# Copying the second half of the stacked K operand by DMA on the sync queue, with that queue now following the shared schedule

A Trainium2 kernel in raw Bass, reviewed for correctness before it was run.

## The reference

~~~python
import math
import jax, jax.numpy as jnp
from jax import lax
import numpy as np
D_MODEL = 1024
BATCH = 1
SEQ = 1024
DEPTH = 1
CHUNK = 64
HEAD_DIM = 64
RMS_EPS = 1e-6
NEG_INF = -1e30
A_HEADS = 8
A_KV_HEADS = 2
A_GROUP = A_HEADS // A_KV_HEADS
A_WINDOW = 128
A_WIN_CHUNKS = A_WINDOW // CHUNK
A_WIDTH = A_HEADS * HEAD_DIM
B_HEADS = 4
B_VDIM = 2 * HEAD_DIM
B_WIDTH = B_HEADS * B_VDIM
B_QBLOCK = 128
MIX_WIDTH = A_WIDTH + B_WIDTH
A_Q_COLS = A_HEADS * HEAD_DIM
A_K_COLS = A_KV_HEADS * HEAD_DIM
A_V_COLS = A_KV_HEADS * HEAD_DIM
A_G_COLS = A_WIDTH
B_Q_COLS = B_HEADS * 2 * HEAD_DIM
B_K_COLS = B_HEADS * 2 * HEAD_DIM
B_V_COLS = B_WIDTH
B_G_COLS = B_WIDTH
IN_WIDTH = A_Q_COLS + A_K_COLS + A_V_COLS + A_G_COLS + B_Q_COLS + B_K_COLS + B_V_COLS + B_G_COLS
kernel_name = "hybrid_swa_sink_diffattn_alibi_sandwich"
def rmsnorm(x, g):
    xf = x.astype(jnp.float32)
    y = xf * lax.rsqrt(jnp.mean(xf * xf, axis=-1, keepdims=True) + RMS_EPS)
    return (y * g.astype(jnp.float32)).astype(x.dtype)
def alibi_slopes(n):
    return jnp.asarray(np.array([2.0 ** (-8.0 * (i + 1) / n) for i in range(n)], dtype=np.float32))
def split_projection(p):
    sizes = [A_Q_COLS, A_K_COLS, A_V_COLS, A_G_COLS, B_Q_COLS, B_K_COLS, B_V_COLS, B_G_COLS]
    offs = [0]
    for s in sizes:
        offs.append(offs[-1] + s)
    return [p[..., offs[i]:offs[i + 1]] for i in range(len(sizes))]
def sliding_window_sink_attention(q, k, v, sinks):
    bsz, t, _, _ = q.shape
    nc = t // CHUNK
    span = A_WIN_CHUNKS * CHUNK
    qb = q.reshape(bsz, nc, CHUNK, A_KV_HEADS, A_GROUP, HEAD_DIM)
    def band(a):
        ac = a.reshape(bsz, nc, CHUNK, A_KV_HEADS, HEAD_DIM)
        ap = jnp.pad(ac, ((0, 0), (A_WIN_CHUNKS - 1, 0), (0, 0), (0, 0), (0, 0)))
        return jnp.concatenate([ap[:, j:j + nc] for j in range(A_WIN_CHUNKS)], axis=2)
    kb, vb = band(k), band(v)
    scale = 1.0 / math.sqrt(HEAD_DIM)
    s = jnp.einsum('bcqkgd,bcskd->bckgqs', qb, kb).astype(jnp.float32) * scale
    chunk_idx = jnp.arange(nc)
    q_pos = chunk_idx[:, None] * CHUNK + jnp.arange(CHUNK)[None, :]
    k_pos = (chunk_idx[:, None] - (A_WIN_CHUNKS - 1)) * CHUNK + jnp.arange(span)[None, :]
    dist = jnp.abs(q_pos[:, :, None] - k_pos[:, None, :]).astype(jnp.float32)
    slopes = alibi_slopes(A_HEADS).reshape(A_KV_HEADS, A_GROUP)
    bias = -slopes[None, :, :, None, None] * dist[:, None, None, :, :]
    valid = (k_pos >= 0)[:, None, None, None, :]
    s = jnp.where(valid[None], s + bias[None], NEG_INF)
    sink = sinks.astype(jnp.float32).reshape(A_KV_HEADS, A_GROUP)[None, None, :, :, None, None]
    sink = jnp.broadcast_to(sink, s.shape[:-1] + (1,))
    p = jax.nn.softmax(jnp.concatenate([s, sink], axis=-1), axis=-1)[..., :-1]
    o = jnp.einsum('bckgqs,bcskd->bcqkgd', p.astype(v.dtype), vb)
    return o.reshape(bsz, t, A_WIDTH)
def differential_attention(q, k, v, lam, lambda_init, subln_g):
    bsz, t = q.shape[0], q.shape[1]
    scale = 1.0 / math.sqrt(HEAD_DIM)
    slopes = alibi_slopes(B_HEADS)
    outs = []
    for i in range(t // B_QBLOCK):
        q0, kl = i * B_QBLOCK, (i + 1) * B_QBLOCK
        qs = q[:, q0:q0 + B_QBLOCK]
        ks, vs = k[:, :kl], v[:, :kl]
        s = jnp.einsum('bqhnd,bshnd->bhnqs', qs, ks).astype(jnp.float32) * scale
        q_pos = q0 + jnp.arange(B_QBLOCK)
        k_pos = jnp.arange(kl)
        dist = jnp.abs(q_pos[:, None] - k_pos[None, :]).astype(jnp.float32)
        allowed = (k_pos[None, :] // CHUNK) <= (q_pos[:, None] // CHUNK)
        s = jnp.where(allowed[None, None, None], s - slopes[None, :, None, None, None] * dist[None, None, None], NEG_INF)
        p = jax.nn.softmax(s, axis=-1)
        attn = p[:, :, 0] - lam * p[:, :, 1]
        outs.append(jnp.einsum('bhqs,bshe->bqhe', attn.astype(v.dtype), vs))
    o = jnp.concatenate(outs, axis=1)
    o = rmsnorm(o, subln_g) * (1.0 - lambda_init)
    return o.reshape(bsz, t, B_WIDTH).astype(v.dtype)
def hybrid_layer(x, layer, w_in, w_out, pre_g, post_g, sinks, lq1, lk1, lq2, lk2, subln_g):
    bsz, t, _ = x.shape
    h = rmsnorm(x, pre_g)
    p = jnp.einsum('btd,de->bte', h, w_in)
    aq, ak, av, ag, bq, bk, bv, bg = split_projection(p)
    ya = sliding_window_sink_attention(
        aq.reshape(bsz, t, A_HEADS, HEAD_DIM),
        ak.reshape(bsz, t, A_KV_HEADS, HEAD_DIM),
        av.reshape(bsz, t, A_KV_HEADS, HEAD_DIM), sinks)
    ya = ya * jax.nn.silu(ag)
    lambda_init = 0.8 - 0.6 * math.exp(-0.3 * layer)
    lam = (jnp.exp(jnp.sum(lq1.astype(jnp.float32) * lk1.astype(jnp.float32)))
           - jnp.exp(jnp.sum(lq2.astype(jnp.float32) * lk2.astype(jnp.float32))) + lambda_init)
    yb = differential_attention(
        bq.reshape(bsz, t, B_HEADS, 2, HEAD_DIM),
        bk.reshape(bsz, t, B_HEADS, 2, HEAD_DIM),
        bv.reshape(bsz, t, B_HEADS, B_VDIM), lam, lambda_init, subln_g)
    yb = yb * jax.nn.silu(bg)
    y = jnp.einsum('bte,ed->btd', jnp.concatenate([ya, yb], axis=-1), w_out)
    return x + rmsnorm(y, post_g)
def setup_inputs(seed: int = 0) -> dict:
    key = jax.random.key(seed)
    ks = jax.random.split(key, 12)
    f32 = jnp.float32
    return {
        "x": jax.random.normal(ks[0], (BATCH, SEQ, D_MODEL), f32),
        "w_in": jax.random.normal(ks[1], (DEPTH, D_MODEL, IN_WIDTH), f32) * D_MODEL ** -0.5,
        "w_out": jax.random.normal(ks[2], (DEPTH, MIX_WIDTH, D_MODEL), f32) * MIX_WIDTH ** -0.5,
        "pre_norm_g": 1.0 + 0.05 * jax.random.normal(ks[3], (DEPTH, D_MODEL), f32),
        "post_norm_g": 1.0 + 0.05 * jax.random.normal(ks[4], (DEPTH, D_MODEL), f32),
        "sinks": 0.5 * jax.random.normal(ks[5], (DEPTH, A_HEADS), f32),
        "lambda_q1": 0.1 * jax.random.normal(ks[6], (DEPTH, HEAD_DIM), f32),
        "lambda_k1": 0.1 * jax.random.normal(ks[7], (DEPTH, HEAD_DIM), f32),
        "lambda_q2": 0.1 * jax.random.normal(ks[8], (DEPTH, HEAD_DIM), f32),
        "lambda_k2": 0.1 * jax.random.normal(ks[9], (DEPTH, HEAD_DIM), f32),
        "subln_g": 1.0 + 0.05 * jax.random.normal(ks[10], (DEPTH, B_VDIM), f32),
    }
def reference(x, w_in, w_out, pre_norm_g, post_norm_g, sinks, lambda_q1, lambda_k1, lambda_q2, lambda_k2, subln_g):
    for layer in range(DEPTH):
        x = hybrid_layer(x, layer, w_in[layer], w_out[layer], pre_norm_g[layer], post_norm_g[layer],
                         sinks[layer], lambda_q1[layer], lambda_k1[layer], lambda_q2[layer],
                         lambda_k2[layer], subln_g[layer])
    return x
_drawn_inputs = setup_inputs
def setup_inputs(seed=0):
    import zlib
    import numpy as np
    out = dict(_drawn_inputs(seed))
    spreads = {}
    factors = {'sinks': 8.0, 'lambda_q1': 3.073, 'lambda_k2': 8.0}
    for name, (base, spread) in spreads.items():
        noise = np.random.default_rng([zlib.crc32(name.encode()), seed]).standard_normal(out[name].shape)
        drawn = base * np.exp(spread * noise) if base else spread * noise
        out[name] = __import__('jax').numpy.asarray(drawn.astype(out[name].dtype))
    for name, factor in factors.items():
        out[name] = (out[name] * factor).astype(out[name].dtype)
    return out
~~~

## The kernel before

This version passed the check below.

Parts that the change does not touch are left out, as marked.

~~~python
import math
import concourse.bass as bass
from concourse import mybir
P = 128
SEQ, D_MODEL = 1024, 1024
CHUNK, HEAD_DIM = 64, 64
EPS = 1e-6
MASKED = -1e30
A_HEADS, A_KV = 8, 2
A_PAIRS = A_HEADS // A_KV
A_WIDTH = A_HEADS * HEAD_DIM
B_HEADS, B_WIDTH = 4, 512
TILES = SEQ // P
KT = D_MODEL // P
CHUNKS = SEQ // CHUNK
STEPS_A = CHUNKS // 2
HALF = 512
LAMBDA_INIT = 0.8 - 0.6 * math.exp(-0.3 * 0)
SCALE = 1.0 / math.sqrt(HEAD_DIM)
AQ, AK = 0, A_WIDTH
AV = AK + A_KV * HEAD_DIM
AG = AV + A_KV * HEAD_DIM
BQ = AG + A_WIDTH
BK = BQ + B_WIDTH
BV = BK + B_WIDTH
BG = BV + B_WIDTH
V_WIDTH = B_WIDTH + A_KV * HEAD_DIM
VG = V_WIDTH // 2
UNITS = [("qB", 0), ("kB", 0), ("qB", 1), ("kA", 0), ("kB", 1), ("qB", 2), ("qA", 0), ("kB", 2),
         ("qA", 1), ("qA", 2), ("qA", 3), ("qB", 3), ("kB", 3), ("gB", 0), ("gB", 1), ("gB", 2),
         ("gA", 0), ("gA", 1), ("gA", 2), ("gA", 3), ("gB", 3)]
NU = len(UNITS)
GATES = [n for n, (kind, _) in enumerate(UNITS) if kind in ("gA", "gB")]
PLAIN = [n for n, (kind, _) in enumerate(UNITS) if kind in ("qA", "kA")]
STACKED = [n for n, (kind, _) in enumerate(UNITS) if kind in ("qB", "kB")]
B_ORDER = [0, 2, 1, 3]
PASSES = 3
LOWS = 4
PIECES = 6
KP = KT * PASSES // PIECES
RAW, SPLIT = 2, 3
WARM_UP = 8
K_MAJOR = 7
V_BANKS = 4
HIGH_AGAIN = [[], [], [], [0, 1], [2, 3], [4], [5, 6], [7]]
Y_PARTS = 3
OUT_FROM = 2 * PIECES * (NU - 2) + PIECES
FIRST_PIECES = 24
B_UNITS = B_HEADS * TILES
PIECES_BESIDE = ([9, 4, 3, 4, 4, 5, 3, 7] + [5, 5, 2, 3, 6, 5, 2, 8] + [5, 5, 3, 4, 3, 5, 3, 6]
                 + [6, 6, 6, 6, 6, 5, 5, 5]
                 + [4, 7, 7, 6, 3, 6, 5, 5] + [6, 1, 5])
SCORES_FIRST = {1, 2, 3, 10, 11, 17, 18, 37}
PIECE_BETWEEN = {16, 36, 37}
OUT_EVERY = 2
# ... lines 56 to 59 left out
def make_schedule():
# ... lines 61 to 95 left out
    for slot in range(len(order) + 3):
# ... lines 97 to 163 left out
        take(max(0, count))
    last = (NU - 1) * 2 * PIECES
    outs = list(range(KT))
    while at < len(pieces):
        take(1)
        vector_parts()
        if outs and at >= OUT_FROM and at % OUT_EVERY == 0:
            steps.append(("split_out", outs.pop(0)))
        if at == last + PIECES + 1:
            steps += [("y_split", 0), ("y_split", 1)]
    steps += [("split_out", k) for k in outs]
# ... lines 175 to 179 left out
SCHEDULE = make_schedule()
def hybrid_layer(nc, x, xT, w_in, w_out, g_columns, post_norm_g, sinks, lambda_q1, lambda_k1,
                 lambda_q2, lambda_k2, subln_g, out):
    F32, F32R = mybir.dt.float32, mybir.dt.float32r
    ALU, ACT = mybir.AluOpType, mybir.ActivationFunctionType
    base = (nc.sbuf_base + 31) // 32 * 32
    KB = 1024
    def place(name, at_kb, shape, dtype=F32):
        return nc.alloc_sbuf_tensor_at(name, shape, dtype, offset=base + int(at_kb * KB))
    hT_hi = place("hT_hi", 0, [P, KT, SEQ], F32R)
    hT_lo = place("hT_lo", 32, [P, KT, SEQ], F32R)
    w_raw = place("w_raw", 64, [P, RAW, KT, P])
    w_hi = place("w_hi", 72, [P, SPLIT, KT, P], F32R)
    w_lo = place("w_lo", 84, [P, SPLIT, KT, P], F32R)
    v_sb = place("v_sb", 96, [P, TILES, V_WIDTH])
    v_shift = place("v_shift", 116, [P, TILES, P])
    k_stack = place("k_stack", 120, [P, 2, 2, SEQ], F32R)
    k_hi, k_lo = k_stack[:, 0], k_stack[:, 1]
    kT_A = place("kT_A", 136, [P, CHUNK + SEQ])
    weights_0 = place("weights_0", 140.25, [P, 2, SEQ])
    weights_1 = place("weights_1", 148.25, [P, SEQ])
    weightsT = place("weightsT", 152.25, [P, TILES, P])
    a_weights = [place("a_weights0", 148.25, [P, 2, A_PAIRS, P]), place("a_weights1", 144.25, [P, 2, A_PAIRS, P])]
    a_weightsT = place("a_weightsT", 152.25, [P, 2, A_PAIRS, P])
    q_places = [164.25, 168.25, 172.25, 176.25, 156.25, 160.25]
    q_stack = [[place(f"q_stack{h}{m}", q_places[b], [P, SEQ], F32R) for m, b in enumerate(pair)]
               for h, pair in enumerate([(0, 1), (2, 3), (1, 4), (3, 5)])]
    out_B = place("out_B", 164.25, [P, B_HEADS, SEQ])
    qT_A = place("qT_A", 180.25, [P, 2, CHUNKS, 2, CHUNK])
    dist_b = place("dist_b", 196.25, [P, SEQ])
    dist_a = place("dist_a", 200.25, [P, 2, P])
    ident = place("ident", 201.25, [P, P])
    on_b = place("on_b", 201.75, [P, 4, P])
    gate = place("gate", 203.75, [P, HALF])
    junk = place("junk", 205.75, [P, P])
    small = place("small", 206.25, [P, 392])
    x_all = place("x_all", 120, [P, KT, SEQ])
    wv_hi = place("wv_hi", 152, [P, 2, KT, VG], F32R)
    wv_lo = place("wv_lo", 172, [P, 2, KT, VG], F32R)
    wv_raw = place("wv_raw", 72, [P, 2, KT, VG])
    squared = [place("squared0", 92, [P, SEQ]), place("squared1", 192, [P, SEQ])]
    diagonals = place("diagonals", 92, [P, SEQ])
    square_sum = place("square_sum", 201.75, [P, SEQ])
    lam_in = place("lam_in", 118, [P, 4, HEAD_DIM])
    ones = place("ones", 119.5, [P, P])
    wo_hi = place("wo_hi", 96, [P, KT, D_MODEL], F32R)
# ... lines 226 to 266 left out
    scores = nc.alloc_psum_tensor("scores", [P, 2048], F32)
    proj = nc.alloc_psum_tensor("proj", [P, 2, HALF], F32)
    banks = nc.alloc_psum_tensor("banks", [P, 1024], F32)
# ... lines 270 to 273 left out
    def sem(name):
        return nc.alloc_semaphore(name)
# ... lines 276 to 301 left out
    scale_spread = sem("scale_spread")
    x_normed = sem("x_normed")
    h_hi_ready = sem("h_hi_ready")
    h_lo_ready = sem("h_lo_ready")
    h_hi_again = sem("h_hi_again")
    h_lo_again = sem("h_lo_again")
    wv_hi_ready = sem("wv_hi_ready")
    wv_lo_ready = sem("wv_lo_ready")
    wv_hi_late = sem("wv_hi_late")
    wv_lo_late = sem("wv_lo_late")
    v_projected = sem("v_projected")
    v_stored = sem("v_stored")
    w_hi_ready = sem("w_hi_ready")
    w_lo_ready = sem("w_lo_ready")
    projected = sem("projected")
    plain_stored = sem("plain_stored")
    stack_hi = sem("stack_hi")
    stack_lo = sem("stack_lo")
    tanh_done = sem("tanh_done")
    gate_done = sem("gate_done")
    gated = sem("gated")
    b_scored = sem("b_scored")
    b_biased = sem("b_biased")
    b_exped = sem("b_exped")
    b_inverted = sem("b_inverted")
    b_ratio = sem("b_ratio")
    b_mixed = sem("b_mixed")
    b_valued = sem("b_valued")
    b_squared = sem("b_squared")
    b_meaned = sem("b_meaned")
    b_rooted = sem("b_rooted")
    b_scaled = sem("b_scaled")
    turned_full = sem("turned_full")
    turned_read = sem("turned_read")
    mixed_read = sem("mixed_read")
    a_scored = sem("a_scored")
    a_biased = sem("a_biased")
# ... lines 339 to 362 left out
    def y_parts(t, to):
        tokens = slice(P * t, P * t + P)
        a_parts = [(to[:, 2 * r:2 * r + 2, tokens].rearrange("p s (c q) -> p s c q", q=CHUNK),
                    qT_A[:, r, 2 * t:2 * t + 2].rearrange("p c s q -> p s c q")) for r in range(2)]
        return a_parts + [(to[:, A_PAIRS:KT, tokens], out_B[:, :, tokens])]
    def token_parts(k):
        return [slice(0, HALF), slice(HALF, SEQ)] if k < 2 else [slice(0, SEQ)]
    def part_count(k, part=None):
        before = sum(len(token_parts(m)) for m in range(k))
        return before + (len(token_parts(k)) if part is None else part + 1)
    def v_bank(n):
        if n < 4:
            return scores[:, HALF * n:HALF * n + VG]
        if n < 6:
            return proj[:, n - 4, 0:VG]
        if n < TILES:
            return (mixed if n < K_MAJOR else turned)[:, 0:VG]
        bank = n % V_BANKS
        return scores[:, HALF * bank:HALF * bank + VG]
    def wait_v_bank(engine, n):
        earlier = n - TILES if n < TILES + V_BANKS else n - V_BANKS
        engine.wait_ge(v_stored, earlier + 1)
    def halves_done(kind, index, half):
        return 2 * UNITS.index((kind, index)) + half + 1
    def plain_count(kind, index, half):
        return 2 * PLAIN.index(UNITS.index((kind, index))) + half + 1
    def stack_count(n, half):
        parts = [2 if UNITS[m][0] == "qB" else 4 for m in STACKED]
        at = STACKED.index(n)
        return 2 * sum(parts[:at]) + parts[at] * (half + 1)
    turned_users = [s for s in SCHEDULE
                    if s[0] in ("b_transpose", "b_finish_transpose", "a_transpose")]
    def turned_count(*step):
        return turned_users.index(step) + 1
    mixed_users = [s for s in SCHEDULE if s[0] == "a_values" or s[0] == "b_values" and s[1] % 4 == 3]
    def mixed_before(step):
        at = SCHEDULE.index(step)
        return sum(SCHEDULE.index(s) < at for s in mixed_users)
    def mixed_parts(u, r):
        parts = [1 + (v % TILES >= TILES // 2) for v in range(u + 1)]
        return sum(parts[:u]) + min(r + 1, parts[u])
    def gate_count(n, half):
        return 2 * GATES.index(n) + half + 1
    def proj_user(n, half):
        return 2 * TILES + 2 * n + half
    def wait_proj_free(engine, filling):
        before = filling - 2
        if before < 0:
# ... lines 411 to 415 left out
        if n in GATES:
            engine.wait_ge(gate_done, gate_count(n, half))
        elif n in STACKED:
            engine.wait_ge(stack_lo, stack_count(n, half))
        else:
            engine.wait_ge(plain_stored, plain_count(*UNITS[n], half))
    w_cols = w_in[0].rearrange("(k p) e -> p k e", p=P)
    def unit_columns(n):
        kind, i = UNITS[n]
        if kind == "kA":
            return [(AK, P)]
        if kind in ("qA", "gA"):
            first = (AQ if kind == "qA" else AG) + HEAD_DIM * i
            return [(first, HEAD_DIM), (first + A_PAIRS * HEAD_DIM, HEAD_DIM)]
        return [({"qB": BQ, "kB": BK, "gB": BG}[kind] + P * i, P)]
    def out_rows(k):
# ... lines 432 to 438 left out
    with nc.Block() as block:
        @block.sync
        def _(sp):
            sp.dma_start(g_column, g_columns[:, :]).then_inc(g_loaded, 16)
            for k in range(KT):
                if k:
                    sp.dma_start(x_all[:, k, :], x_slabs[:, k, :]).then_inc(x_loaded[k + 1], 16)
                sp.dma_start(wv_raw[:, 0, k, :], w_cols[:, k, BV:BV + VG]).then_inc(wv_loaded[k], 16)
            for i, (first, count, to) in enumerate(v_runs):
                sp.dma_start(wv_raw[:, 1, :, to:to + count],
                             w_cols[:, :, first:first + count]).then_inc(wv_loaded[KT + i], 16)
            def load_small():
                sp.dma_start(sink_in, sinks[0:1, :].to_broadcast([P, A_HEADS])).then_inc(small_loaded, 16)
                sp.dma_start(sub_g, subln_g.rearrange("a e -> e a")).then_inc(small_loaded, 16)
                for v, vector in enumerate((lambda_q1, lambda_k1, lambda_q2, lambda_k2)):
                    sp.dma_start(lam_in[:, v, 0:HEAD_DIM],
                                 vector[0:1, :].to_broadcast([P, HEAD_DIM])).then_inc(small_loaded, 16)
            def load_w(n):
                if n >= RAW:
                    sp.wait_ge(w_hi_ready, n - RAW + 1)
                    sp.wait_ge(w_lo_ready, LOWS * (n - RAW + 1))
                to = 0
                for first, count in unit_columns(n):
                    sp.dma_start(w_raw[:, n % RAW, :, to:to + count],
                                 w_cols[:, :, first:first + count]).then_inc(w_loaded[n % RAW], 16)
                    to += count
            def load_wo(k):
                to = 0
                for first, count in out_rows(k):
                    sp.dma_start(wo_raw[to:to + count, k, :],
                                 w_out[0, first:first + count, :]).then_inc(wo_loaded[k], 16)
                    to += count
            load_w(0)
            load_small()
            load_w(1)
            sp.wait_ge(pads_made, 1)
            sp.wait_ge(v_stored, 2 * TILES)
            a_cols = slice(B_WIDTH, V_WIDTH)
            sp.dma_start(v_shift[CHUNK:P, :, :], v_sb[0:CHUNK, :, a_cols]).then_inc(v_shifted, 16)
            sp.dma_start(v_shift[0:CHUNK, 1:TILES, :],
                         v_sb[CHUNK:P, 0:TILES - 1, a_cols]).then_inc(v_shifted, 16)
            for n in range(2, NU):
                load_w(n)
            sp.wait_ge(turned_full, len(turned_users))
            for k in range(KT):
                load_wo(k)
            sp.wait_ge(projected, 2 * NU)
            sp.wait_ge(gated, 2 * len(GATES))
            sp.dma_start(post_g[:, :],
                         post_norm_g[0:1, :].to_broadcast([P, D_MODEL])).then_inc(post_g_loaded, 16)
            for t in range(TILES):
                if t >= 2:
                    sp.wait_ge(y_added, 2 * t - 2)
                sp.dma_start(x_res[:, t % 2, :], x[0, t * P:(t + 1) * P, :]).then_inc(res_loaded[t % 2], 16)
            for t in range(2):
                sp.wait_ge(stored[t], 16 * 2 * (TILES // 2))
        @block.gpsimd
        def _(pool):
            def low_weights(n, part):
                k = slice(part * KT // LOWS, (part + 1) * KT // LOWS)
                pool.wait_ge(w_hi_ready, n + 1)
                nc.gpsimd.tensor_tensor(w_lo[:, n % SPLIT, k], w_raw[:, n % RAW, k],
                                        w_hi[:, n % SPLIT, k].bitcast(F32), ALU.subtract).then_inc(w_lo_ready, 1)
            def root(out_, in_, width, done):
                nc.gpsimd.tensor_tensor(out_, in_, neg_half[:, 0:width], ALU.pow).then_inc(done, 1)
# ... lines 504 to 507 left out
            nc.gpsimd.affine_select(out=ident[:, :], in_=ident[:, :], compare_op=ALU.not_equal, fill=1.0,
                                    base=0, pattern=[[-1, P]], channel_multiplier=1).then_inc(ident_made, 1)
            nc.gpsimd.iota(dist_b[:, :], [[-1, SEQ]], base=SEQ - P, channel_multiplier=1,
                           allow_small_or_imprecise_dtypes=True).then_inc(dist_made, 1)
            nc.gpsimd.iota(dist_a[:, 1, :], [[-1, P]], base=CHUNK, channel_multiplier=1,
                           allow_small_or_imprecise_dtypes=True).then_inc(dist_made, 1)
            pool.wait_ge(half_made, 1)
            for part in range(KT // 2):
                if part == 2:
                    pool.wait_ge(x_meaned, 1)
                    root(x_scale, x_mean, TILES, x_scaled)
                k = slice(2 * part, 2 * part + 2)
                pool.wait_ge(wv_hi_late, part + 1)
                nc.gpsimd.tensor_tensor(wv_lo[:, 1, k], wv_raw[:, 1, k], wv_hi[:, 1, k].bitcast(F32),
                                        ALU.subtract).then_inc(wv_lo_late, 1)
            for n in (0, 1):
                for part in range(LOWS):
# ... lines 525 to 548 left out
        def _(act):
            def high_x(k):
                for part, tokens in enumerate(token_parts(k)):
                    act.wait_ge(x_loaded[k + part if k == 0 else k + 1], 16)
                    nc.scalar.activation(hT_hi[:, k, tokens], x_all[:, k, tokens], ACT.Copy,
                                         scale=g_column[:, k:k + 1]).then_inc(h_hi_ready, 1)
# ... lines 555 to 564 left out
            def high_again(t):
                tokens = slice(P * t, P * t + P)
                act.wait_ge(x_normed, KT)
                act.wait_ge(v_projected, TILES + t + 1)
                nc.scalar.activation(hT_hi[:, :, tokens], x_all[:, :, tokens], ACT.Copy).then_inc(h_hi_again, 1)
            def high_weights(n):
                act.wait_ge(w_loaded[n % RAW], load_count(n))
                if n >= SPLIT:
                    act.wait_ge(projected, 2 * (n - SPLIT) + 2)
                nc.scalar.activation(w_hi[:, n % SPLIT], w_raw[:, n % RAW], ACT.Copy).then_inc(w_hi_ready, 1)
            for part, tokens in enumerate(token_parts(0)):
                act.dma_start(x_all[:, 0, tokens], x_slabs[:, 0, tokens]).then_inc(x_loaded[part], 16)
            act.wait_ge(g_loaded, 16)
            for k in range(KT):
                high_x(k)
                if k:
                    act.wait_ge(wv_loaded[k], 16)
                    nc.scalar.activation(wv_hi[:, 0, k], wv_raw[:, 0, k], ACT.Copy).then_inc(wv_hi_ready, 1)
                square_x(k)
            for i in range(2):
                act.wait_ge(wv_loaded[KT + i], 16)
            for part in range(KT // 2):
                k = slice(2 * part, 2 * part + 2)
                nc.scalar.activation(wv_hi[:, 1, k], wv_raw[:, 1, k], ACT.Copy).then_inc(wv_hi_late, 1)
            act.wait_ge(x_scaled, 1)
            for t in range(TILES):
# ... lines 591 to 601 left out
            for step, *i in SCHEDULE:
                if step == "split" and i[0] >= 2:
                    high_weights(i[0])
                elif step == "split_out":
                    k = i[0]
                    act.wait_ge(wo_loaded[k], 16 * len(out_rows(k)))
                    act.wait_ge(turned_full, len(turned_users))
                    nc.scalar.activation(wo_hi[:, k, :], wo_raw[:, k, :], ACT.Copy).then_inc(wo_hi_ready, 1)
                elif step == "store":
                    n, half = i
                    kind, head = UNITS[n]
                    source = proj[:, proj_user(n, half) % 2, :]
                    tokens = slice(HALF * half, HALF * half + HALF)
                    act.wait_ge(projected, 2 * n + half + 1)
                    if kind == "qB":
                        for m in range(2):
                            own = slice(HEAD_DIM * m, HEAD_DIM * (m + 1))
                            nc.scalar.activation(q_stack[head][m][own, tokens], source[own, :], ACT.Copy,
                                                 scale=SCALE / slope_b(head)).then_inc(stack_hi, 1)
                    elif kind == "kB":
                        if head:
                            act.wait_ge(b_scored, 2 * TILES * head)
                        for m in range(2):
                            own = slice(HEAD_DIM * m, HEAD_DIM * (m + 1))
                            for part in (own, slice(HEAD_DIM * (1 - m), HEAD_DIM * (2 - m))):
                                nc.scalar.activation(k_hi[part, m, tokens], source[own, :],
                                                     ACT.Copy).then_inc(stack_hi, 1)
                    elif kind == "kA":
                        to = kT_A[:, CHUNK + HALF * half:CHUNK + HALF * half + HALF]
                        nc.scalar.activation(to, source, ACT.Copy).then_inc(plain_stored, 1)
                    elif kind == "qA":
                        act.wait_ge(slopes_made, 4 * A_PAIRS)
                        nc.scalar.activation(a_half(head, half), by_chunk(source), ACT.Copy,
                                             scale=q_scale[:, head:head + 1]).then_inc(plain_stored, 1)
                    else:
                        g = gate_count(n, half) - 1
                        if g:
                            act.wait_ge(gated, g)
                        nc.scalar.activation(gate[:, :], source, ACT.Tanh, scale=0.5).then_inc(tanh_done, 1)
                elif step == "b_exp":
                    u = i[0]
                    keys = P * (u % TILES + 1)
                    for m in range(2):
                        w = weights_1[:, 0:keys] if m else weights_0[:, u % 2, 0:keys]
                        act.wait_ge(b_biased, 2 * u + m + 1)
                        nc.scalar.activation(w, w, ACT.Exp, scale=-1.0, bias=min_b[:, 2 * u + m:2 * u + m + 1],
                                             accum_out=sum_b[:, 2 * u + m:2 * u + m + 1]).then_inc(b_exped, 1)
                elif step == "b_transpose":
# ... lines 650 to 656 left out
                    nc.scalar.activation(weightsT[:, 4 * r:4 * r + blocks, :],
                                         turned[:, 0:P * blocks].rearrange("p (b q) -> p b q", q=P),
                                         ACT.Copy).then_inc(turned_read, 1)
                elif step == "b_square":
                    f = i[0]
# ... lines 662 to 671 left out
                elif step == "b_finish_transpose":
# ... lines 673 to 676 left out
                    nc.scalar.activation(out_B[:, B_ORDER.index(f // 2), tokens], turned[:, :],
                                         ACT.Copy, scale=out_g).then_inc(turned_read, 1)
                elif step == "a_exp":
                    c = i[0]
# ... lines 681 to 688 left out
                elif step == "a_transpose":
# ... lines 690 to 695 left out
                    nc.scalar.activation(a_weightsT[:, c % 2], turned[:, :].rearrange("p (j q) -> p j q", q=P),
                                         ACT.Copy).then_inc(turned_read, 1)
                elif step == "y_split":
                    t = i[0]
                    tokens = slice(P * t, P * t + P)
                    half = t // 4
                    act.wait_ge(projected, 2 * NU - 1 + half)
                    act.wait_ge(gated, 2 * len(GATES) - 1 + half)
                    for to, part in y_parts(t, hT_hi):
                        nc.scalar.activation(to, part, ACT.Copy).then_inc(y_hi_ready, 1)
                elif step == "out_project":
                    t, half = i
# ... lines 708 to 724 left out
        def _(dve):
            def low_x(k):
                for part, tokens in enumerate(token_parts(k)):
                    dve.wait_ge(h_hi_ready, part_count(k, part))
                    nc.vector.scalar_tensor_tensor(hT_lo[:, k, tokens], x_all[:, k, tokens], g_column[:, k:k + 1],
                                                   hT_hi[:, k, tokens].bitcast(F32), ALU.mult,
                                                   ALU.subtract).then_inc(h_lo_ready, 1)
            def low_wv(k):
                if k:
# ... lines 734 to 736 left out
                nc.vector.tensor_tensor(wv_lo[:, 0, k], wv_raw[:, 0, k], wv_hi[:, 0, k].bitcast(F32),
                                        ALU.subtract).then_inc(wv_lo_ready, 1)
            def add_squares(k):
                dve.wait_ge(x_squared, k + 1)
# ... lines 741 to 744 left out
            def constants():
# ... lines 746 to 763 left out
                lower = dist_a[CHUNK:P, 1, :]
                nc.vector.tensor_scalar(lower, lower, float(CHUNK), None, ALU.subtract).then_inc(dist_ready, 1)
                dve.wait_ge(dist_ready, 1)
                for d in (dist_b[:, :], dist_a[:, 1, :]):
                    nc.vector.scalar_tensor_tensor(d, d, -1.0, d, ALU.mult, ALU.min).then_inc(dist_ready, 1)
                dve.wait_ge(dist_ready, 3)
                nc.vector.memset(dist_b[0:CHUNK, SEQ - CHUNK:SEQ], MASKED).then_inc(dist_ready, 1)
                nc.vector.tensor_copy(dist_a[:, 0, CHUNK:P], dist_a[:, 1, CHUNK:P]).then_inc(dist_ready, 1)
                nc.vector.memset(dist_a[:, 0, 0:CHUNK], MASKED).then_inc(dist_ready, 1)
            def make_lambda():
                dve.wait_ge(lam_exped, 1)
                nc.vector.tensor_tensor(lam_dif, lam_exp[:, 1:2], lam_exp[:, 0:1],
                                        ALU.subtract).then_inc(consts_made, 1)
                dve.wait_ge(consts_made, 6)
                nc.vector.tensor_scalar(neg_lam, lam_dif, LAMBDA_INIT, None, ALU.subtract).then_inc(consts_made, 1)
            dve.wait_ge(wv_loaded[0], 16)
            nc.vector.tensor_copy(wv_hi[:, 0, 0], wv_raw[:, 0, 0]).then_inc(wv_first, 1)
# ... lines 781 to 799 left out
            for t in range(TILES):
                tokens = slice(P * t, P * t + P)
                dve.wait_ge(h_hi_again, t + 1)
                nc.vector.tensor_tensor(hT_lo[:, :, tokens], x_all[:, :, tokens], hT_hi[:, :, tokens].bitcast(F32),
                                        ALU.subtract).then_inc(h_lo_again, 1)
                if t == 4:
                    make_lambda()
            dve.wait_ge(h_lo_again, TILES)
            nc.vector.memset(kT_A[:, 0:CHUNK], 0.0).then_inc(pads_made, 1)
            dve.wait_ge(dist_ready, 6)
            for step, *i in SCHEDULE:
                if step == "store_low":
                    n, half = i
                    kind, head = UNITS[n]
                    source = proj[:, proj_user(n, half) % 2, :]
                    tokens = slice(HALF * half, HALF * half + HALF)
                    dve.wait_ge(stack_hi, stack_count(n, half))
                    for m in range(2):
                        own = slice(HEAD_DIM * m, HEAD_DIM * (m + 1))
                        other = slice(HEAD_DIM * (1 - m), HEAD_DIM * (2 - m))
                        if kind == "qB":
                            q = q_stack[head][m]
                            nc.vector.scalar_tensor_tensor(
                                q[other, tokens], source[own, :], SCALE / slope_b(head), q[own, tokens].bitcast(F32),
                                ALU.mult, ALU.subtract).then_inc(stack_lo, 1)
                        else:
                            for part in (own, other):
                                nc.vector.tensor_tensor(k_lo[part, m, tokens], source[own, :],
                                                        k_hi[own, m, tokens].bitcast(F32),
                                                        ALU.subtract).then_inc(stack_lo, 1)
                elif step == "gate":
                    n, half = i
                    kind, head = UNITS[n]
                    g = gate_count(n, half) - 1
                    tokens = slice(HALF * half, HALF * half + HALF)
                    source = proj[:, proj_user(n, half) % 2, :]
                    o = by_chunk(out_B[:, B_ORDER.index(head), tokens]) if kind == "gB" else a_half(head, half)
                    dve.wait_ge(tanh_done, g + 1)
                    nc.vector.scalar_tensor_tensor(gate[:, :], gate[:, :], 1.0, source,
                                                   ALU.add, ALU.mult).then_inc(gate_done, 1)
                    dve.wait_ge(gate_done, g + 1)
                    if kind == "gB":
                        dve.wait_ge(turned_read, turned_count("b_finish_transpose", 2 * head + half))
                    else:
                        dve.wait_ge(mixed_read, mixed_users.index(("a_values", STEPS_A - 1)) + 1)
                    nc.vector.tensor_tensor(o, by_chunk(gate[:, :]), o, ALU.mult).then_inc(gated, 1)
                elif step == "split_out":
                    k = i[0]
                    dve.wait_ge(wo_hi_ready, k + 1)
                    nc.vector.tensor_tensor(wo_lo[:, k, :], wo_raw[:, k, :], wo_hi[:, k, :].bitcast(F32),
                                            ALU.subtract).then_inc(wo_lo_ready, 1)
                elif step == "b_mix":
                    u = i[0]
                    keys = P * (u % TILES + 1)
                    dve.wait_ge(b_exped, 2 * u + 2)
                    pair = slice(2 * u, 2 * u + 2)
                    nc.vector.reciprocal(inv_b[:, pair], sum_b[:, pair]).then_inc(b_inverted, 1)
                    dve.wait_ge(b_inverted, u + 1)
# ... lines 858 to 860 left out
                    dve.wait_ge(b_ratio, u + 1)
                    for first in range(0, keys, HALF):
                        part = slice(first, min(first + HALF, keys))
                        w0, w1 = weights_0[:, u % 2, part], weights_1[:, part]
                        nc.vector.scalar_tensor_tensor(w0, w1, mix_b[:, u:u + 1], w0, ALU.mult,
# ... lines 866 to 896 left out
                elif step == "a_scores":
# ... lines 898 to 906 left out
                    for c in (2 * p, 2 * p + 1):
# ... lines 908 to 916 left out
                        nc.vector.tensor_tensor(sink_arg[:, s:s + 4], min_a[:, s:s + 4], neg_sink,
                                                ALU.subtract).then_inc(a_sinked, 1)
                elif step == "a_weights":
                    c = i[0]
# ... lines 921 to 932 left out
                elif step == "y_split":
                    t = i[0]
                    tokens = slice(P * t, P * t + P)
                    for p, ((to, part), (high, _)) in enumerate(zip(y_parts(t, hT_lo), y_parts(t, hT_hi))):
                        dve.wait_ge(y_hi_ready, Y_PARTS * t + p + 1)
                        nc.vector.tensor_tensor(to, part, high.bitcast(F32), ALU.subtract).then_inc(y_lo_ready, 1)
                elif step == "post":
                    t = i[0]
# ... lines 941 to 964 left out
        def _(pe):
            V_PASSES = ((hT_hi, wv_hi), (hT_lo, wv_hi), (hT_hi, wv_lo))
# ... lines 967 to 1001 left out
            for n in range(K_MAJOR, 2 * TILES):
# ... lines 1003 to 1013 left out
                for p in range(PASSES):
                    if n == TILES and p == 2:
                        pe.wait_ge(wv_lo_late, KT // 2)
                    for k in range(KT):
                        done = project_v(n, k, p)
                done.then_inc(v_projected, 1)
            for step, *i in SCHEDULE:
                if step == "project":
# ... lines 1022 to 1029 left out
                    which, first = divmod(p * KP, KT)
                    if n == 0 and which == 1:
                        pe.wait_ge(h_lo_again, TILES // 2 * (half + 1))
                    if which == PASSES - 1:
                        pe.wait_ge(w_lo_ready, LOWS * (n + 1))
                    w, h = ((w_hi, hT_hi), (w_hi, hT_lo), (w_lo, hT_hi))[which]
                    for k in range(first, first + KP):
                        last = nc.tensor.matmul(to, w[:, slot, k, :], h[:, k, HALF * half:HALF * half + HALF],
                                                start=(p == 0 and k == first),
                                                stop=(p == PIECES - 1 and k == KT - 1))
                    if p == PIECES - 1:
                        last.then_inc(projected, 1)
                elif step == "b_scores":
                    u = i[0]
                    head, block_ = divmod(u, TILES)
                    keys = P * (block_ + 1)
                    pe.wait_ge(stack_lo, max(stack_count(UNITS.index((kind, head)), block_ // 4)
                                             for kind in ("qB", "kB")))
                    if u == 3 * TILES:
                        pe.wait_ge(a_biased, A_PAIRS * CHUNKS)
                    if u == 0:
                        pe.wait_ge(v_stored, 2 * TILES)
                    for m in range(2):
                        if u:
                            pe.wait_ge(b_biased, 2 * u - 1 + m)
                        for first in range(0, keys, HALF):
                            width = min(HALF, keys - first)
                            for which, k in enumerate((k_hi, k_lo)):
                                last = nc.tensor.matmul(scores[:, 1024 * m + first:1024 * m + first + width],
                                                        q_stack[head][m][:, P * block_:P * block_ + P],
                                                        k[:, m, first:first + width],
                                                        start=(which == 0), stop=(which == 1))
                        last.then_inc(b_scored, 1)
                elif step == "b_transpose":
                    u, r = i
                    pe.wait_ge(b_mixed, mixed_parts(u, r))
                    if u or r:
# ... lines 1067 to 1071 left out
                elif step == "b_values":
                    u = i[0]
                    head, blocks = u // TILES, u % TILES + 1
                    pe.wait_ge(turned_read, turned_count("b_transpose", u, (blocks - 1) // 4))
                    if u % 4 == 0 and mixed_before((step, *i)):
                        pe.wait_ge(mixed_read, mixed_before((step, *i)))
                    for b in range(blocks):
                        last = nc.tensor.matmul(mixed[:, P * (u % 4):P * (u % 4) + P], weightsT[:, b, :],
                                                v_sb[:, b, P * head:P * head + P],
                                                start=(b == 0), stop=(b == blocks - 1))
                    last.then_inc(b_valued, 1)
                elif step == "b_finish_transpose":
                    f = i[0]
                    pe.wait_ge(mixed_read, mixed_users.index(("b_values", 4 * f + 3)) + 1)
                    pe.wait_ge(turned_read, turned_count(step, f) - 1)
                    for j in range(4):
# ... lines 1088 to 1145 left out
INPUTS = ["x", "xT", "w_in", "w_out", "g_columns", "post_norm_g", "sinks", "lambda_q1", "lambda_k1",
          "lambda_q2", "lambda_k2", "subln_g"]
def kernel(**inputs):
# ... lines 1149 to 1156 left out
    args = [nc.dram_tensor(name, a.shape, mybir.dt.from_np(a.dtype), kind="ExternalInput").ap()
            for name, a in arrays.items()]
    out = nc.dram_tensor("out", (1, SEQ, D_MODEL), mybir.dt.float32, kind="ExternalOutput").ap()
# ... lines 1160 to 1163 left out
~~~

## The change

Each K unit of the differential attention must sit on both 64-partition halves, as a high and a low part. Until now ScalarE and VectorE each wrote every part twice. This version has them write only their own half, and the sync engine copies both parts to the other half by SBUF-to-SBUF DMA through an fp32 view, `k_moves`. The sync engine walks `SCHEDULE` so that these copies interleave with the weight loads, and PE waits on one completion semaphore per token half before it scores.

~~~diff
--- before.py
+++ after.py
@@ -194,8 +194,9 @@
     v_sb = place("v_sb", 96, [P, TILES, V_WIDTH])
     v_shift = place("v_shift", 116, [P, TILES, P])
     k_stack = place("k_stack", 120, [P, 2, 2, SEQ], F32R)
     k_hi, k_lo = k_stack[:, 0], k_stack[:, 1]
+    k_moves = place("k_moves", 120, [P, 2, 2, SEQ])
     kT_A = place("kT_A", 136, [P, CHUNK + SEQ])
     weights_0 = place("weights_0", 140.25, [P, 2, SEQ])
     weights_1 = place("weights_1", 148.25, [P, SEQ])
     weightsT = place("weightsT", 152.25, [P, TILES, P])
@@ -316,8 +317,9 @@
     projected = sem("projected")
     plain_stored = sem("plain_stored")
     stack_hi = sem("stack_hi")
     stack_lo = sem("stack_lo")
+    k_moved = [sem("k_moved0"), sem("k_moved1")]
     tanh_done = sem("tanh_done")
     gate_done = sem("gate_done")
     gated = sem("gated")
     b_scored = sem("b_scored")
@@ -386,11 +388,9 @@
         return 2 * UNITS.index((kind, index)) + half + 1
     def plain_count(kind, index, half):
         return 2 * PLAIN.index(UNITS.index((kind, index))) + half + 1
     def stack_count(n, half):
-        parts = [2 if UNITS[m][0] == "qB" else 4 for m in STACKED]
-        at = STACKED.index(n)
-        return 2 * sum(parts[:at]) + parts[at] * (half + 1)
+        return 4 * STACKED.index(n) + 2 * (half + 1)
     turned_users = [s for s in SCHEDULE
                     if s[0] in ("b_transpose", "b_finish_transpose", "a_transpose")]
     def turned_count(*step):
         return turned_users.index(step) + 1
@@ -476,10 +476,22 @@
             a_cols = slice(B_WIDTH, V_WIDTH)
             sp.dma_start(v_shift[CHUNK:P, :, :], v_sb[0:CHUNK, :, a_cols]).then_inc(v_shifted, 16)
             sp.dma_start(v_shift[0:CHUNK, 1:TILES, :],
                          v_sb[CHUNK:P, 0:TILES - 1, a_cols]).then_inc(v_shifted, 16)
-            for n in range(2, NU):
+            def move_k(n, half):
+                tokens = slice(HALF * half, HALF * half + HALF)
+                sp.wait_ge(stack_lo, stack_count(n, half))
+                for m in range(2):
+                    own, other = (slice(HEAD_DIM * e, HEAD_DIM * (e + 1)) for e in (m, 1 - m))
+                    sp.dma_start(k_moves[other, :, m, tokens],
+                                 k_moves[own, :, m, tokens]).then_inc(k_moved[half], 16)
+            for n in range(2, 2 + RAW):
                 load_w(n)
+            for step, *i in SCHEDULE:
+                if step == "low" and i[1] == LOWS - 1 and i[0] + RAW < NU:
+                    load_w(i[0] + RAW)
+                elif step == "store_low" and UNITS[i[0]][0] == "kB":
+                    move_k(*i)
             sp.wait_ge(turned_full, len(turned_users))
             for k in range(KT):
                 load_wo(k)
             sp.wait_ge(projected, 2 * NU)
@@ -622,11 +634,10 @@
                         if head:
                             act.wait_ge(b_scored, 2 * TILES * head)
                         for m in range(2):
                             own = slice(HEAD_DIM * m, HEAD_DIM * (m + 1))
-                            for part in (own, slice(HEAD_DIM * (1 - m), HEAD_DIM * (2 - m))):
-                                nc.scalar.activation(k_hi[part, m, tokens], source[own, :],
-                                                     ACT.Copy).then_inc(stack_hi, 1)
+                            nc.scalar.activation(k_hi[own, m, tokens], source[own, :],
+                                                 ACT.Copy).then_inc(stack_hi, 1)
                     elif kind == "kA":
                         to = kT_A[:, CHUNK + HALF * half:CHUNK + HALF * half + HALF]
                         nc.scalar.activation(to, source, ACT.Copy).then_inc(plain_stored, 1)
                     elif kind == "qA":
@@ -822,12 +833,11 @@
                             nc.vector.scalar_tensor_tensor(
                                 q[other, tokens], source[own, :], SCALE / slope_b(head), q[own, tokens].bitcast(F32),
                                 ALU.mult, ALU.subtract).then_inc(stack_lo, 1)
                         else:
-                            for part in (own, other):
-                                nc.vector.tensor_tensor(k_lo[part, m, tokens], source[own, :],
-                                                        k_hi[own, m, tokens].bitcast(F32),
-                                                        ALU.subtract).then_inc(stack_lo, 1)
+                            nc.vector.tensor_tensor(k_lo[own, m, tokens], source[own, :],
+                                                    k_hi[own, m, tokens].bitcast(F32),
+                                                    ALU.subtract).then_inc(stack_lo, 1)
                 elif step == "gate":
                     n, half = i
                     kind, head = UNITS[n]
                     g = gate_count(n, half) - 1
@@ -1044,8 +1054,10 @@
                     head, block_ = divmod(u, TILES)
                     keys = P * (block_ + 1)
                     pe.wait_ge(stack_lo, max(stack_count(UNITS.index((kind, head)), block_ // 4)
                                              for kind in ("qB", "kB")))
+                    for half in range(block_ // 4 + 1):
+                        pe.wait_ge(k_moved[half], 32 * (head + 1))
                     if u == 3 * TILES:
                         pe.wait_ge(a_biased, A_PAIRS * CHUNKS)
                     if u == 0:
                         pe.wait_ge(v_stored, 2 * TILES)
~~~

## The check

The check is the build for the chip, then a run in the instruction-level simulator with its race detector on. The run must end, and the outputs must be finite and agree with the reference within bounds. The ways it can end:

A. it passes
B. a data race: two accesses to the same memory (SBUF, PSUM or DRAM) that nothing orders, a PSUM bank conflict among them
C. a semaphore race: a wait that different increments can meet, or an increment or clear that is not ordered with a wait and can change what the wait sees
D. deadlock or hang: instructions wait on each other for ever, whether the build finds the cycle, the simulator stops, or the run times out
E. NaN or inf turns up in an output or on the way
F. wrong values: finite, but they differ from the reference by more than the check allows
G. a read of memory that was never written or still holds another tile's data, or an access out of bounds
H. the build refuses the kernel: no space, an operand or instruction that the hardware rules do not allow, or a check of the builder such as low-precision accumulation
I. the chip stops the program with an error

## The review, before the run

**Coverage of `k_stack`.** For m=0, ACT and DVE write partitions 0:64 and the DMA fills 64:128. For m=1 the halves swap. Source and destination never overlap, and the two copies touch different `m`. `k_moves` has the same offset (120) and shape as `k_stack`, so `[other, :, m, tokens]` carries hi and lo together. The bits equal those the engines wrote before, so numerics do not change.

**Data ready before the copy.** SP waits `stack_lo >= stack_count(n, half)`. DVE raises it only after waiting `stack_hi` for the same count, so both the ACT and the DVE writes precede the DMA. PE already relied on this chain.

**Counts.** Each stacked unit now gives 2 increments per half on `stack_hi` and on `stack_lo`, for qB and kB alike. `4 * STACKED.index(n) + 2 * (half + 1)` matches: qB0 gives 2, 4; kB0 gives 6, 8; kB3 ends at 32. `wait_proj_free`, the DVE wait and the PE wait share the function.

**`k_moved`.** Two DMAs of 16 per head and half give 32, and PE waits `32 * (head + 1)`. The total needs both copies, so a partial count from one cannot satisfy it. Blocks 0-3 read only keys below 512 and wait for half 0. Blocks 4-7 wait for both halves.

Head h+1 cannot add early. Its ACT store waits `b_scored >= 2 * TILES * head`, which follows every PE wait of the previous head.

**Reuse of the buffer.** The same `b_scored` wait orders head h+1's writes after PE's reads. PE waited for the copies first, so it also orders them after the previous DMA's reads and writes. For head 0 the region held `x_all`. PE waits `h_lo_again` 4 then 8 in unit 0, so `projected` of unit 1 follows the last read. `wo_hi` reaches into this region (96-128 KB), but ACT writes it only after `turned_full`.

**DMA legality.** Both sides are fp32. A float32r destination would count as a cast, which the Trainium skill's "DMA: Bandwidth & Descriptors" leaves to the GpSimd queue; the fp32 view avoids that. The partition is dim 0, later dims stay within the row, and 64 partitions are legal. A builder rule about who produces float32r operands is a small risk, because half of the operand is now written under another tensor name.

**SP order and deadlock.** In its loop of weight loads SP used to block only on weight readiness; now a `move_k` wait can hold back later loads. `load_w(n + 2)` sits at the last `low` of unit n, which is due before that unit's third pass. So `load_w(8)` precedes kB1's `store_low`, and a move waiting for head 0's scores (about 57 pieces in, unit 4) withholds only unit 9 and later. Scores of a head come after the `store_low` of the halves they read, since DVE would already have locked otherwise. No cycle appears.

**Least trusted place.** The loop `if step == "low" and i[1] == LOWS - 1` has no `i[0] >= 2` filter, while ACT's `split` has one and `make_schedule` is mostly hidden.
- If `low` steps for units 0 or 1 were in the schedule, `load_w(2)` or `load_w(3)` would be issued twice. It would overwrite `w_raw` under ACT's read and spoil the `w_loaded` counts.
- The explicit preface `range(2, 2 + RAW)` fits a schedule whose `low` steps begin at 2. Then loads 4 to 20 come once each, bounded by `i[0] + RAW < NU`.

The visible lines cannot fully close this.

Uninitialised reads: every byte of K that PE reads is written by an engine or by a move it waited for.

Chances: A 0.70, B 0.08, C 0.04, D 0.09, E 0.01, F 0.02, G 0.01, H 0.04, I 0.01.

Forecast: A

## The result

The version read memory that it had not written, or went out of bounds.

~~~text
RuntimeError: Attempt to read data for sbuf tensor k_moves_57 (id: 14) accessed memory that's potentially conflicting with
  - k_stack_56 (line 188, 
~~~

## The repair

A later version passed the same check. Against the failing version:

~~~diff
--- before.py
+++ after.py
@@ -189,19 +189,18 @@
     hT_hi = place("hT_hi", 0, [P, KT, SEQ], F32R)
     hT_lo = place("hT_lo", 32, [P, KT, SEQ], F32R)
     w_raw = place("w_raw", 64, [P, RAW, KT, P])
     w_hi = place("w_hi", 72, [P, SPLIT, KT, P], F32R)
     w_lo = place("w_lo", 84, [P, SPLIT, KT, P], F32R)
     v_sb = place("v_sb", 96, [P, TILES, V_WIDTH])
     v_shift = place("v_shift", 116, [P, TILES, P])
     k_stack = place("k_stack", 120, [P, 2, 2, SEQ], F32R)
     k_hi, k_lo = k_stack[:, 0], k_stack[:, 1]
-    k_moves = place("k_moves", 120, [P, 2, 2, SEQ])
     kT_A = place("kT_A", 136, [P, CHUNK + SEQ])
     weights_0 = place("weights_0", 140.25, [P, 2, SEQ])
     weights_1 = place("weights_1", 148.25, [P, SEQ])
     weightsT = place("weightsT", 152.25, [P, TILES, P])
     a_weights = [place("a_weights0", 148.25, [P, 2, A_PAIRS, P]), place("a_weights1", 144.25, [P, 2, A_PAIRS, P])]
     a_weightsT = place("a_weightsT", 152.25, [P, 2, A_PAIRS, P])
     q_places = [164.25, 168.25, 172.25, 176.25, 156.25, 160.25]
     q_stack = [[place(f"q_stack{h}{m}", q_places[b], [P, SEQ], F32R) for m, b in enumerate(pair)]
                for h, pair in enumerate([(0, 1), (2, 3), (1, 4), (3, 5)])]
@@ -476,20 +475,20 @@
             a_cols = slice(B_WIDTH, V_WIDTH)
             sp.dma_start(v_shift[CHUNK:P, :, :], v_sb[0:CHUNK, :, a_cols]).then_inc(v_shifted, 16)
             sp.dma_start(v_shift[0:CHUNK, 1:TILES, :],
                          v_sb[CHUNK:P, 0:TILES - 1, a_cols]).then_inc(v_shifted, 16)
             def move_k(n, half):
                 tokens = slice(HALF * half, HALF * half + HALF)
                 sp.wait_ge(stack_lo, stack_count(n, half))
                 for m in range(2):
                     own, other = (slice(HEAD_DIM * e, HEAD_DIM * (e + 1)) for e in (m, 1 - m))
-                    sp.dma_start(k_moves[other, :, m, tokens],
-                                 k_moves[own, :, m, tokens]).then_inc(k_moved[half], 16)
+                    sp.dma_start(k_stack[other, :, m, tokens].bitcast(F32),
+                                 k_stack[own, :, m, tokens].bitcast(F32)).then_inc(k_moved[half], 16)
             for n in range(2, 2 + RAW):
                 load_w(n)
             for step, *i in SCHEDULE:
                 if step == "low" and i[1] == LOWS - 1 and i[0] + RAW < NU:
                     load_w(i[0] + RAW)
                 elif step == "store_low" and UNITS[i[0]][0] == "kB":
                     move_k(*i)
             sp.wait_ge(turned_full, len(turned_users))
             for k in range(KT):
~~~

## Which parts matter

Each of these was run through the same check:

- only the part of the repair at lines 485 to 486 (from `sp.dma_start(k_moves[other, :, m, tokens],`) of the failing version: passed the check

## Why

**The fault.** The line `k_moves = place("k_moves", 120, [P, 2, 2, SEQ])` allocates a second tensor over the bytes of `k_stack`. Both start at 120 KB, and each takes 2 x 2 x 1024 x 4 bytes, which is 16 KB per partition. The second tensor serves as an fp32 view for the copies in `move_k`.

The simulator does not treat it as a view. It keeps account of which tensor the bytes belong to, and it refuses a DMA's read of SBUF through a tensor while the bytes still belong to another.

**Order of events.** ScalarE writes `k_hi[own, m, tokens]` and VectorE writes `k_lo[own, m, tokens]`. Both are slices of `k_stack`, so the bytes belong to `k_stack`.

SP then waits on `stack_lo` and issues a DMA whose source is `k_moves[own, :, m, tokens]`. That source has never been written under the name `k_moves`. The simulator stops with "Attempt to read data for sbuf tensor k_moves_57", and the conflicting tensor it lists is `k_stack_56`.

**No move could have passed.**
- The sources are partitions 0:64 for m=0 and 64:128 for m=1.
- The destinations are 64:128 for m=0 and 0:64 for m=1.
- The only writes through `k_moves` are these destinations, and they never meet a source. Every source byte was last written through `k_stack`, whichever move comes first.

The semaphores play no part, because the wait on `stack_lo` already orders the engine writes before the read.

**Other overlays in the kernel.** Many tensors share bytes at different times, for example `x_all` at 120, which lies over `k_stack`, or `out_B` over `q_stack`. Such an overlay is filled under its own name before it is read. `k_moves` expects to read what another name wrote.

**The repair.** The two lines of the `sp.dma_start` call now name `k_stack[other, :, m, tokens].bitcast(F32)` and `k_stack[own, :, m, tokens].bitcast(F32)`. The run with only this part passed, so these lines decide. Removing the `place("k_moves", ...)` line is tidying: the tensor passed the check when left allocated and unused.

The addresses, dtype and semaphores of the copy are unchanged. The repair therefore corrects the name under which the bytes are accessed and does not alter the data flow. It is still more than a mute, because the reads and writes now go through one tensor, and the check, with its race detector on, passed in that form.

**Not settled.** The message is cut off, so it does not show which move stopped or whether other tensors were listed. PE reads through `k_stack` bytes that the DMA wrote through `k_moves`, and a refusal there is likely as well if only the source were renamed (not run). Whether the copy would pass as float32r on both sides, with no bitcast, is also not run.

## On a chip

Probably only the checker objects: `k_moves` and `k_stack` have the same offset and shape, and the Trainium skill's "SBUF — State Buffer" describes a compute engine's operand as a start address with steps and counts, while its "DMA: Bandwidth & Descriptors" describes a descriptor as moving bytes from one address to another; neither holds a tensor name. The copy would read the bytes that the engines wrote, after the same `stack_lo` wait. This rests on the code and those pages; no chip run is shown.

## The review in hindsight

The step that went wrong is "Uninitialised reads: every byte of K that PE reads is written by an engine or by a move it waited for." It followed bytes, and only PE's reads. The DMA's own source read, `k_moves[own, :, m, tokens]`, was never put to the question of which tensor had written it.

The review had the pieces. It saw that `k_moves` has "the same offset (120) and shape", and it took "the fp32 view" to be a view, although `place` makes a separate allocation. It also noticed that half of the operand is "written under another tensor name", but it filed that as a builder rule about float32r and gave G 0.01.

Listing the writers of `k_moves` would have shown it: only the `other` halves are ever written under that name, while every read is of an `own` half. The file also shows the `.bitcast` form, `k_hi[own, m, tokens].bitcast(F32)`, in the VectorE lines that the change itself edits.

The place named as least trusted, the `low` steps in the SP loop, stands unchanged in the version that passed.

## What to carry to other kernels

When a change adds a second allocation over live bytes to see them in another dtype, list the writes made under the new name and compare them with its reads. The simulator here refuses a DMA's read of SBUF bytes that another tensor last wrote, however well semaphores order the two. Reinterpret the owning tensor with `.bitcast` instead: in this kernel that alone made the copies pass. An overlay that is filled under its own name before it is read is a different case, and this kernel uses many of those.
